# A change to a kernel

A Trainium2 kernel in Tile. Each change is traced through the code before it is run; then its result is given, and at the end why.

## The inputs

From the reference program:

~~~python
D_MODEL = 1024
BATCH = 1
SEQ = 512
DEPTH = 2
N_META = 16
DN_HEADS = 4
DN_DK = 128
DN_DV = 128
DN_KEY = DN_HEADS * DN_DK
DN_VAL = DN_HEADS * DN_DV
CONV_W = 4
CHUNK = 64
SA_HEADS = 8
SA_DH = 64
SA_W = SA_HEADS * SA_DH
IDX_HEADS = 8
IDX_DH = 64
K_MAX = 256
Q_BLOCK = 128
ROPE_THETA = 10000.0
MIX_W = DN_VAL + SA_W
N_GROUPS = 4
EXP_PER_GROUP = 8
N_EXPERTS = N_GROUPS * EXP_PER_GROUP
TOP_K_IN_GROUP = 2
D_EXPERT = 256
DEEPNORM_ALPHA = (2.0 * DEPTH) ** 0.25
DEEPNORM_BETA = (8.0 * DEPTH) ** -0.25
SPLIT_SIZES = (DN_KEY, DN_KEY, DN_VAL, DN_VAL, DN_HEADS, DN_HEADS,
               SA_W, SA_W, SA_W, IDX_HEADS * IDX_DH, IDX_DH, IDX_HEADS)
SPLIT_POINTS = tuple(int(s) for s in np.cumsum(SPLIT_SIZES)[:-1])
D_IN_PROJ = int(sum(SPLIT_SIZES))
VALUE_COLS = (2, 8)
kernel_name = 'hybrid_deltanet_dsa_hmoe'
F32 = jnp.float32
_drawn_inputs = setup_inputs
def setup_inputs(seed: int = 0) -> dict:
    key = jax.random.key(seed)
    ks = jax.random.split(key, 20)
    nrm = lambda k, shape, s: jax.random.normal(k, shape, F32) * s
    d_sc = D_MODEL ** -0.5
    col_scale = np.concatenate([np.full((s,), DEEPNORM_BETA if i in VALUE_COLS else 1.0, np.float32)
                                for i, s in enumerate(SPLIT_SIZES)])
    dt = jnp.exp(jax.random.uniform(ks[5], (DEPTH, DN_HEADS), F32, math.log(1e-3), math.log(1e-1)))
    return {
        'x': nrm(ks[0], (BATCH, SEQ, D_MODEL), 1.0),
        'meta_tokens': nrm(ks[1], (N_META, D_MODEL), 1.0),
        'w_in': nrm(ks[2], (DEPTH, D_MODEL, D_IN_PROJ), d_sc) * jnp.asarray(col_scale),
        'conv_w': nrm(ks[3], (DEPTH, CONV_W, 2 * DN_KEY + DN_VAL), CONV_W ** -0.5),
        'a_log': jnp.log(jax.random.uniform(ks[4], (DEPTH, DN_HEADS), F32, 1.0, 16.0)),
        'dt_bias': dt + jnp.log(-jnp.expm1(-dt)),
        'dn_norm_g': 1.0 + nrm(ks[6], (DEPTH, DN_DV), 0.02),
        'w_out': nrm(ks[7], (DEPTH, MIX_W, D_MODEL), MIX_W ** -0.5 * DEEPNORM_BETA),
        'ln1_g': 1.0 + nrm(ks[8], (DEPTH, D_MODEL), 0.02),
        'ln1_b': nrm(ks[9], (DEPTH, D_MODEL), 0.02),
        'w_grp': nrm(ks[10], (DEPTH, D_MODEL, N_GROUPS), d_sc),
        'b_grp': nrm(ks[11], (DEPTH, N_GROUPS), 0.01),
        'w_rtr': nrm(ks[12], (DEPTH, D_MODEL, N_EXPERTS), d_sc),
        'b_rtr': nrm(ks[13], (DEPTH, N_EXPERTS), 0.01),
        'w1': nrm(ks[14], (DEPTH, N_EXPERTS, D_MODEL, D_EXPERT), d_sc),
        'w3': nrm(ks[15], (DEPTH, N_EXPERTS, D_MODEL, D_EXPERT), d_sc),
        'w2': nrm(ks[16], (DEPTH, N_EXPERTS, D_EXPERT, D_MODEL), D_EXPERT ** -0.5 * DEEPNORM_BETA),
        'ln2_g': 1.0 + nrm(ks[17], (DEPTH, D_MODEL), 0.02),
        'ln2_b': nrm(ks[18], (DEPTH, D_MODEL), 0.02),
    }
def setup_inputs(seed=0):
    import zlib
    import numpy as np
    out = dict(_drawn_inputs(seed))
    spreads = {}
    factors = {'dn_norm_g': 8.0, 'b_grp': 5.812, 'b_rtr': 6.286}
    for name, (base, spread) in spreads.items():
        noise = np.random.default_rng([zlib.crc32(name.encode()), seed]).standard_normal(out[name].shape)
        drawn = base * np.exp(spread * noise) if base else spread * noise
        out[name] = __import__('jax').numpy.asarray(drawn.astype(out[name].dtype))
    for name, factor in factors.items():
        out[name] = (out[name] * factor).astype(out[name].dtype)
    return out
~~~

## The kernel

This version passes the check below. Parts that the changes do not touch are left out, as marked.

~~~python
import math
from contextlib import ExitStack
import concourse.bass as bass
import concourse.tile as tile
from concourse import mybir
from concourse.bass import ds
from concourse._compat import with_exitstack
F32 = mybir.dt.float32
F32R = mybir.dt.float32r
BF = mybir.dt.bfloat16
I32 = mybir.dt.int32
AF = mybir.ActivationFunctionType
OP = mybir.AluOpType
AX = mybir.AxisListType
PSUM = bass.MemoryType.PSUM
DRAM = bass.MemoryType.DRAM
P = 128
T = 528
NT = 5
OFF = [0, 16, 144, 272, 400]
CNT = [16, 128, 128, 128, 128]
D = 1024
KT = 8
HALF = 264
DEPTH = 2
ALPHA = (2.0 * DEPTH) ** 0.25
BIG = 4096.0
NEG = -1e30
GONE = -3e38
LEVELS = [2, 4, 8, 16, 32, 64]
C_ID, C_TRI, C_MD, C_MC, C_L1, C_LV = 0, 128, 256, 384, 512, 640
C_IOTA = C_LV + 128 * len(LEVELS)
C_AE = C_IOTA + 64
C_TOK = C_AE + 32
C_PAR = C_TOK + 5
C_ST = C_PAR + 1
N_CST = C_ST + 128
def _mm(nc, out, lhsT, rhs, start=True, stop=True):
    nc.tensor.matmul(out, lhsT=lhsT, rhs=rhs, start=start, stop=stop)
@with_exitstack
def trunk(ctx, tc, a, out, dbg=None, depth=DEPTH, stop=None):
    nc = tc.nc
    dbg = dbg or {}
    def dump(name, ap):
        if name in dbg:
            nc.sync.dma_start(dbg[name], ap)
    cpool = ctx.enter_context(tc.tile_pool(name="consts", bufs=1))
    upool = ctx.enter_context(tc.tile_pool(name="units", bufs=12))
    wpool = ctx.enter_context(tc.tile_pool(name="weights", bufs=2))
    tpool = ctx.enter_context(tc.tile_pool(name="temps", bufs=8))
    mpool = ctx.enter_context(tc.tile_pool(name="mats", bufs=2))
    spool = ctx.enter_context(tc.tile_pool(name="small", bufs=2))
    psA = ctx.enter_context(tc.tile_pool(name="psA", bufs=2, space=PSUM))
    psB = ctx.enter_context(tc.tile_pool(name="psB", bufs=2, space=PSUM))
    psC = ctx.enter_context(tc.tile_pool(name="psC", bufs=2, space=PSUM))
    dpool = ctx.enter_context(tc.tile_pool(name="dram", bufs=1, space=DRAM))
    def unit(name, dt=F32):
        return upool.tile([P, 4 * T], dt, name=name, tag="u")
    def temp(name):
        return tpool.tile([P, T + 3], F32, name=name, tag="t")
    def pa(name, w=512):
        t = psA.tile([P, 512], F32, name=name, tag="a")
        return t
    def pb(name):
        return psB.tile([P, 1024], F32, name=name, tag="b")
    def pc(name):
        return psC.tile([P, 512], F32, name=name, tag="c")
    h = cpool.tile([P, NT, D], F32, name="h")
    nc.sync.dma_start(h[:16, 0, :], a["meta"])
    for t in range(1, NT):
        nc.sync.dma_start(h[:, t, :], a["x"][(t - 1) * P:t * P])
    cst = cpool.tile([P, N_CST], F32, name="cst")
    nc.sync.dma_start(cst, a["cst"])
    ident = cst[:, C_ID:C_ID + P]
    tri = cst[:, C_TRI:C_TRI + P]
    maskd = cst[:, C_MD:C_MD + P]
    maskc = cst[:, C_MC:C_MC + P]
    rope = cpool.tile([P, 2, T], F32, name="rope")
    nc.sync.dma_start(rope, a["rope"])
    ones = cpool.tile([P, P], F32, name="ones")
    nc.vector.memset(ones, 1.0)
    mhalf = cpool.tile([P, 24], F32, name="mhalf")
    nc.vector.memset(mhalf, -0.5)
    phalf = cpool.tile([P, 24], F32, name="phalf")
    nc.vector.memset(phalf, 0.5)
    onesb = cpool.tile([P, P], BF, name="onesb")
    nc.vector.memset(onesb, 1.0)
    trib = cpool.tile([P, P], BF, name="trib")
    nc.vector.tensor_copy(trib, cst[:, C_ST:C_ST + P])
    def bcast(src, l, n, name, pool=spool):
        t = pool.tile([P, n], F32, name=name)
        nc.sync.dma_start(t, bass.AP(tensor=src.tensor, offset=src.offset + l * n, ap=[[0, P], [1, n]]))
        return t
    def row_bcast(src, l):
        t = wpool.tile([P, D], F32, name="lnrow", tag="wr", bufs=3)
        nc.sync.dma_start(t, bass.AP(tensor=src.tensor, offset=src.offset + l * D, ap=[[0, P], [1, D]]))
        return t
    def rpow(dst, src, expo, w, n=P):
        nc.gpsimd.tensor_tensor(dst, src, expo[:n, :w], op=OP.pow)
    def layer_norm(t, g, b):
        n = CNT[t]
        st = spool.tile([P, 2, 6], F32, name="bst")
        for i in range(2):
            nc.vector.bn_stats(st[:n, i, :], h[:n, t, i * 512:(i + 1) * 512])
        mv = spool.tile([P, 4], F32, name="mv")
        nc.vector.bn_aggr(mv[:n, 0:2], st[:n])
        nc.vector.tensor_scalar(mv[:n, 2:3], mv[:n, 1:2], 1e-5, None, op0=OP.add)
        rpow(mv[:n, 3:4], mv[:n, 2:3], mhalf, 1, n)
        nc.vector.scalar_tensor_tensor(h[:n, t, :], h[:n, t, :], mv[:n, 0:1], g[:n], op0=OP.subtract, op1=OP.mult)
        nc.vector.scalar_tensor_tensor(h[:n, t, :], h[:n, t, :], mv[:n, 3:4], b[:n], op0=OP.mult, op1=OP.add)
    def transposed(t, emit):
        n = CNT[t]
        for j in range(2):
            p = pa("tp")
            for k in range(4):
                nc.tensor.transpose(p[:, k * P:k * P + n], h[:n, t, (4 * j + k) * P:(4 * j + k + 1) * P],
                                    ident[:n, :n])
            emit(j, p.rearrange("p (k c) -> p k c", k=4)[:, :, :n])
    def split(hi, lo, src, lo_engine):
        nc.scalar.copy(hi, src)
        lo_engine.tensor_tensor(lo, src, hi, op=OP.subtract)
    for l in range(depth):
        tiles_q = range(NT) if l + 1 < DEPTH else range(1, NT)
        hh = [unit(f"hh{j}", F32R) for j in range(2)]
        hl = [unit(f"hl{j}", F32R) for j in range(2)]
        for t in range(NT):
            def emit(j, p, t=t):
                sl = (slice(None), slice(None), slice(OFF[t], OFF[t] + CNT[t]))
                hi = hh[j].rearrange("p (k c) -> p k c", k=4)[sl]
                lo = hl[j].rearrange("p (k c) -> p k c", k=4)[sl]
                split(hi, lo, p, nc.vector)
            transposed(t, emit)
        cw = spool.tile([P, 48], F32, name="cw")
        nc.sync.dma_start(cw, a["conv"][l])
        ng = spool.tile([P, 1], F32, name="ng")
        nc.sync.dma_start(ng, a["ng"][l])
        alog = bcast(a["alog"], l, 4, "alog")
        dtb = bcast(a["dtb"], l, 4, "dtb")
        def project(ct, evac, m=P):
            raw = wpool.tile([P, D], F32, name="wr", tag="wr", bufs=3)
            nc.sync.dma_start(raw[:, :KT * m], a["w_in"][l, ct][:, :KT * m])
            hi = wpool.tile([P, D], F32R, name="wh", tag="wh")
            lo = wpool.tile([P, D], F32R, name="wl", tag="wl")
            split(hi[:, :KT * m], lo[:, :KT * m], raw[:, :KT * m], nc.gpsimd)
            for half in range(2):
                p = pa("pj")[:, :HALF]
                c0 = half * HALF
                for k in range(KT):
                    xs = (k % 4) * T + c0
                    x_hi = hh[k // 4][:, xs:xs + HALF]
                    x_lo = hl[k // 4][:, xs:xs + HALF]
                    w_hi, w_lo = hi[:, k * m:(k + 1) * m], lo[:, k * m:(k + 1) * m]
                    _mm(nc, p[:m], w_hi, x_hi, start=(k == 0), stop=False)
                    _mm(nc, p[:m], w_hi, x_lo, start=False, stop=False)
                    _mm(nc, p[:m], w_lo, x_hi, start=False, stop=(k == KT - 1))
                evac(half, p)
        def project_to(ct, dst, scale=1.0, m=P):
            def evac(half, p):
                nc.scalar.activation(dst[:m, half * HALF:(half + 1) * HALF], p[:m], AF.Copy, scale=scale)
            project(ct, evac, m)
        def apply_rope(dst, raw, m=P):
            sw = temp("sw")
            for b in range(0, m, 64):
                nc.sync.dma_start(sw[b:b + 32, :T], raw[b + 32:b + 64, :T])
                nc.sync.dma_start(sw[b + 32:b + 64, :T], raw[b:b + 32, :T])
            nc.gpsimd.tensor_tensor(sw[:m, :T], sw[:m, :T], rope[:m, 1, :], op=OP.mult)
            nc.vector.tensor_tensor(dst[:m], raw[:m, :T], rope[:m, 0, :], op=OP.mult)
            nc.vector.tensor_tensor(dst[:m], dst[:m], sw[:m, :T], op=OP.add)
        misc = temp("misc")
        project_to(32, misc, 1.0, 80)
        kix = mpool.tile([P, T], F32, name="kix", bufs=1)
        apply_rope(kix, misc, 64)
        nc.sync.dma_start(kix[64:128, :], kix[0:64, :])
        sm = spool.tile([P, NT, 16], F32, name="sm")
        nc.gpsimd.memset(sm[:, 0, :], 0.0)
        p = pc("smp")
        for t in range(NT):
            n = CNT[t]
            nc.tensor.transpose(p[:n, t * 80:t * 80 + 80], misc[:80, OFF[t]:OFF[t] + n], ident[:80, :80])
        pv = p[:, :400].rearrange("p (t c) -> p t c", t=NT)[:, :, 64:80]
        nc.vector.tensor_copy(sm[:16, 0, :], pv[:16, 0, :])
        nc.vector.tensor_copy(sm[:, 1:, :], pv[:, 1:, :])
        wi = spool.tile([P, NT, 8], F32, name="wi")
        nc.vector.tensor_scalar(wi, sm[:, :, 0:8], 8.0 ** -0.5, None, op0=OP.mult)
        bt = sm[:, :, 8:12].rearrange("p t h -> p h t")
        at = sm[:, :, 12:16].rearrange("p t h -> p h t")
        G = 4 * NT
        def gate(name):
            return spool.tile([P, 4, NT], F32, name=name)
        def hb(v):
            return v[:, :, None].to_broadcast([P, 4, NT])
        beta = gate("beta")
        nc.scalar.activation(beta, bt, AF.Tanh, scale=0.5)
        nc.vector.tensor_scalar(beta, beta, 0.5, 0.5, op0=OP.mult, op1=OP.add)
        xa = gate("xa")
        nc.vector.tensor_tensor(xa, at, hb(dtb), op=OP.add)
        ea = gate("ea")
        nc.scalar.activation(ea, xa, AF.Abs)
        nc.scalar.activation(ea, ea, AF.Exp, scale=-1.0)
        den = gate("den")
        nc.vector.tensor_scalar(den, ea, 2.0, None, op0=OP.add)
        nc.vector.reciprocal(den, den)
        uu = gate("uu")
        nc.vector.tensor_tensor(uu, ea, den, op=OP.mult)
        u2 = gate("u2")
        nc.vector.tensor_tensor(u2, uu, uu, op=OP.mult)
        ser = gate("ser")
        nc.vector.tensor_scalar(ser, u2, 2.0 / 15, 2.0 / 13, op0=OP.mult, op1=OP.add)
        for c in (11, 9, 7, 5, 3, 1):
            nc.vector.tensor_tensor(ser, ser, u2, op=OP.mult)
            nc.vector.tensor_scalar(ser, ser, 2.0 / c, None, op0=OP.add)
        nc.vector.tensor_tensor(ser, ser, uu, op=OP.mult)
        sp = gate("sp")
        nc.vector.scalar_tensor_tensor(sp, xa, 0.0, ser, op0=OP.max, op1=OP.add)
        eal = spool.tile([P, 4], F32, name="eal")
        nc.scalar.activation(eal, alog, AF.Exp)
        g = gate("g")
        nc.vector.memset(g[:, :, 0:1], 0.0)
        nc.vector.scalar_tensor_tensor(g[:, :, 1:], sp[:, :, 1:], -1.0, hb(eal)[:, :, 1:], op0=OP.mult, op1=OP.mult)
        nc.vector.scalar_tensor_tensor(g[:16, :, 0:1], sp[:16, :, 0:1], -1.0, hb(eal)[:16, :, 0:1],
                                       op0=OP.mult, op1=OP.mult)
        gf = g.rearrange("p h t -> p (h t)")
# ... lines 223 to 228 left out
        nc.vector.tensor_tensor(ekd.rearrange("p h t -> p (h t)"), p[:, 32:32 + G], gc.rearrange("p h t -> p (h t)"),
                                op=OP.subtract)
        nc.scalar.activation(ekd, ekd, AF.Exp)
        egl = gate("egl")
        nc.scalar.activation(egl.rearrange("p h t -> p (h t)"), p[:, 32:32 + G], AF.Exp)
        egc = gate("egc")
        nc.scalar.activation(egc, gc, AF.Exp)
        qix = unit("qix")
        for j in range(4):
            raw = temp("raw")
            project_to(28 + j, raw, 0.125)
            apply_rope(qix[:, j * T:(j + 1) * T], raw)
        scores = unit("scores")
        def logit_tile(p, lhs, rhs, t, n):
            w = OFF[t] + CNT[t]
            if w <= 512:
                _mm(nc, p[:n, :w], lhs, rhs[:, :w])
                return p[:n, :w]
            for i in range(2):
                _mm(nc, p[:n, i * 512:i * 512 + HALF], lhs, rhs[:, i * HALF:(i + 1) * HALF])
            return p.rearrange("p (i c) -> p i c", i=2)[:n, :, :HALF]
        def like(x, t):
            w = OFF[t] + CNT[t]
            return x if w <= 512 else x.rearrange("p (i c) -> p i c", i=2)
        def index_scores(t):
            w, o = OFF[t] + P, OFF[t]
            sc = scores[:, (t - 1) * T:(t - 1) * T + w]
            for hd in range(8):
# ... lines 257 to 261 left out
                if hd == 0:
                    nc.vector.tensor_scalar(sc, r, wi[:, t, 0:1], None, op0=OP.mult)
                else:
                    nc.vector.scalar_tensor_tensor(sc, r, wi[:, t, hd:hd + 1], sc, op0=OP.mult, op1=OP.add)
            nc.vector.scalar_tensor_tensor(sc[:, o:], maskc, -1.0, sc[:, o:], op0=OP.mult, op1=OP.add)
        masks = unit("masks")
        m0 = mpool.tile([P, 16], F32, name="m0", bufs=1)
        def select_keys(t):
            w, o = OFF[t] + P, OFF[t]
            sc = scores[:, (t - 1) * T:(t - 1) * T + w]
            top = spool.tile([P, 8], F32, name="top")
            for r in range(16):
                nc.vector.max(top, sc)
                nc.vector.match_replace(out=sc, in_to_replace=top, in_values=sc, imm_value=GONE)
            mk = masks[:, (t - 1) * T:(t - 1) * T + w]
            nc.vector.tensor_scalar(mk, sc, -2e38, 1e30, op0=OP.is_ge, op1=OP.mult)
            nc.vector.tensor_tensor(mk[:, o:], mk[:, o:], maskc, op=OP.add)
# ... lines 279 to 292 left out
        vm = mpool.tile([P, 512], F32, name="vm", bufs=1)
# ... lines 294 to 304 left out
        hng = spool.tile([P, 1], F32, name="hng")
        nc.vector.tensor_scalar(hng, ng, 0.5, None, op0=OP.mult)
        for hd in range(4):
            dn = unit("dn")
            dk = unit("dk")
            nk = spool.tile([P, 2, NT], F32, name="nk")
            rk = spool.tile([P, 2, NT], F32, name="rk")
# ... lines 312 to 338 left out
            Bc = spool.tile([P, 3, NT], F32, name="Bc")
# ... lines 340 to 348 left out
            def evac_z(half, p):
                s = slice(half * HALF, (half + 1) * HALF)
                nc.scalar.activation(zth[:, s], p, AF.Tanh, scale=0.5)
                nc.vector.tensor_scalar(zraw[:, s], p, hng, None, op0=OP.mult)
# ... lines 353 to 355 left out
            S = None
            for t in range(NT):
# ... lines 358 to 368 left out
                dec = mpool.tile([P, P], F32, name="dec", bufs=3)
# ... lines 370 to 372 left out
                qe = mpool.tile([P, P], F32, name="qe", bufs=3)
# ... lines 374 to 378 left out
                LT = mpool.tile([P, P], F32, name="LT", bufs=3)
                AT = mpool.tile([P, P], F32, name="AT", bufs=3)
# ... lines 381 to 384 left out
                X = mpool.tile([P, P], F32, name="X", bufs=3)
                XT = mpool.tile([P, P], F32, name="XT", bufs=3)
# ... lines 387 to 391 left out
                for li, s in enumerate(LEVELS):
# ... lines 393 to 397 left out
                    Y = mpool.tile([P, P], F32, name="Y", bufs=3)
# ... lines 399 to 405 left out
                vnew = mpool.tile([P, P], F32, name="vnew", bufs=3)
                p2 = pc("vp")
                if t:
                    p = pc("wp")
                    _mm(nc, p[:, 0:n], kg(t)[:n], XT[:n, :n])
                    wT = mpool.tile([P, P], F32, name="wT", bufs=3)
# ... lines 412 to 417 left out
                if t in tiles_q:
# ... lines 419 to 422 left out
                    sc1 = spool.tile([P, 4], F32, name="sc1")
                    junk = mpool.tile([P, P], F32, name="junk", bufs=2)
# ... lines 425 to 431 left out
                    on = mpool.tile([P, P], F32, name="on", bufs=2)
# ... lines 433 to 437 left out
                if not last:
                    p = pc("sp")
                    _mm(nc, p[:, 0:P], kdv(t)[:n], vnew[:n])
                    Sn = mpool.tile([P, P], F32, name="S", bufs=4)
# ... lines 442 to 445 left out
                    S = Sn
        mh = [unit(f"mh{j}", F32R) for j in range(2)]
        ml = [unit(f"ml{j}", F32R) for j in range(2)]
        q0 = OFF[tiles_q[0]]
# ... lines 450 to 452 left out
        for t in tiles_q:
# ... lines 454 to 456 left out
            for pair in range(4):
                po = pc("po")
                for hd in (2 * pair, 2 * pair + 1):
# ... lines 460 to 463 left out
                    st = spool.tile([P, 3], F32, name="st", bufs=4)
# ... lines 465 to 475 left out
                    ptm = mpool.tile([P, P], F32, name="ptm", bufs=2)
# ... lines 477 to 481 left out
                    for tk in range(1, t + 1):
                        _mm(nc, po[hp:hp + 64, :n], vk[:, tk - 1, hd * 64:hd * 64 + 64], pt[:, (tk - 1) * P:tk * P],
                            start=False, stop=(tk == t))
                s = slice(pair * T + o, pair * T + o + n)
                split(mh[1][:, s], ml[1][:, s], po[:, :n], nc.vector)
        if "mixT" in dbg:
            for j in range(2):
                nc.sync.dma_start(dbg["mixT"][j], mh[j].bitcast(F32))
                nc.sync.dma_start(dbg["mixT"][2 + j], ml[j].bitcast(F32))
            return
        woh, wol = [], []
        for j in range(4):
            woh.append(unit(f"woh{j}", F32R))
            wol.append(unit(f"wol{j}", F32R))
            for i in range(2):
                raw = wpool.tile([P, D], F32, name="wr", tag="wr", bufs=3)
                nc.sync.dma_start(raw, a["w_out"][l, 2 * j + i])
                split(woh[j][:, i * D:(i + 1) * D], wol[j][:, i * D:(i + 1) * D], raw,
                      nc.vector if i else nc.gpsimd)
        lng, lnb = (row_bcast(a["ln1" + nm], l) for nm in ("_g", "_b"))
        wr = spool.tile([P, KT, 36], F32, name="wr36")
        nc.sync.dma_start(wr, a["w_r"][l])
        br = bcast(a["b_r"], l, 36, "br")
        lgt = spool.tile([P, NT, 36], F32, name="lgt", bufs=1)
        nc.gpsimd.memset(lgt[:, 0, :], 0.0)
        hs = dpool.tile([T - q0, D], F32, name=f"hs{l}")
        for t in tiles_q:
            n, o = CNT[t], OFF[t]
            p = pb("mo")
            for half in range(2):
                for k in range(KT):
                    s = slice((k % 4) * T + o, (k % 4) * T + o + n)
                    x_hi, x_lo = mh[k // 4][:, s], ml[k // 4][:, s]
                    ws = slice((k % 2) * D + half * 512, (k % 2) * D + half * 512 + 512)
                    w_hi, w_lo = woh[k // 2][:, ws], wol[k // 2][:, ws]
                    po = p[:n, half * 512:(half + 1) * 512]
                    _mm(nc, po, x_hi, w_hi, start=(k == 0), stop=False)
                    _mm(nc, po, x_hi, w_lo, start=False, stop=False)
                    _mm(nc, po, x_lo, w_hi, start=False, stop=(k == KT - 1))
            nc.vector.scalar_tensor_tensor(h[:n, t, :], h[:n, t, :], ALPHA, p[:n, :], op0=OP.mult, op1=OP.add)
            layer_norm(t, lng, lnb)
            nc.sync.dma_start(hs[o - q0:o - q0 + n, :], h[:n, t, :])
            hT = wpool.tile([P, KT, P], F32, name="hT", tag="wh")
            def emit(j, p, n=n, hT=hT):
                if j:
                    nc.vector.tensor_copy(hT[:, 4:8, :n], p)
                else:
                    nc.scalar.copy(hT[:, 0:4, :n], p)
            transposed(t, emit)
            p = pc("rt")
            for k in range(KT):
                _mm(nc, p[:n, 0:36], hT[:, k, :n], wr[:, k, :], start=(k == 0), stop=(k == KT - 1))
            nc.vector.tensor_tensor(lgt[:n, t, :], p[:n, 0:36], br[:n], op=OP.add)
            nc.scalar.mul(h[:n, t, :], h[:n, t, :], ALPHA)
        if "h1" in dbg and l == depth - 1:
            nc.sync.dma_start(dbg["h1"], hs)
            nc.sync.dma_start(dbg["lgt"], lgt)
        if stop == "h1" and l == depth - 1:
            return
        areas = [[unit("rta"), 0], [unit("rtb"), 0]]
        def rt(name, *shape, area=0):
            u, o = areas[area]
            w = NT * math.prod(shape)
            areas[area][1] = o + w
            v = u[:, o:o + w]
            if not shape:
                return v
            v = v.rearrange("p (t x) -> p t x", t=NT)
            if len(shape) == 2:
                v = v.rearrange("p t (a b) -> p t a b", a=shape[0])
            return v
        def first_max(x, m, name, w):
            eq = rt(name, w)
            key = rt(name + "k", w)
            nc.vector.tensor_tensor(eq, x, m[:, :, None].to_broadcast([P, NT, w]), op=OP.is_equal)
            nc.vector.tensor_tensor(key, eq, cst[:, None, C_IOTA:C_IOTA + w].to_broadcast([P, NT, w]), op=OP.mult)
            nc.vector.scalar_tensor_tensor(key, eq, 100.0, key, op0=OP.mult, op1=OP.subtract)
            kmax = rt(name + "m")
            nc.vector.tensor_reduce(kmax, key, axis=AX.X, op=OP.max)
            nc.vector.tensor_tensor(eq, key, kmax[:, :, None].to_broadcast([P, NT, w]), op=OP.is_equal)
            return eq
        gl = lgt[:, :, 0:4]
        gm = rt("gm")
        nc.vector.tensor_reduce(gm, gl, axis=AX.X, op=OP.max)
        og1 = first_max(gl, gm, "og1", 4)
        ge = rt("ge", 4)
        nc.vector.tensor_tensor(ge, gl, gm[:, :, None].to_broadcast([P, NT, 4]), op=OP.subtract)
        nc.scalar.activation(ge, ge, AF.Exp)
        gs = rt("gs")
        nc.vector.tensor_reduce(gs, ge, axis=AX.X, op=OP.add)
        gp = rt("gp")
        nc.vector.reciprocal(gp, gs)
        el = rt("el", 4, 8)
        for gi in range(4):
            nc.vector.tensor_tensor(el[:, :, gi, :], lgt[:, :, 4 + 8 * gi:12 + 8 * gi],
                                    og1[:, :, gi:gi + 1].to_broadcast([P, NT, 8]), op=OP.mult)
        ig = rt("ig", 8)
        nc.vector.tensor_reduce(ig, el.rearrange("p t g j -> p t j g"), axis=AX.X, op=OP.add)
        m1 = rt("m1")
        nc.vector.tensor_reduce(m1, ig, axis=AX.X, op=OP.max)
        o1 = first_max(ig, m1, "o1", 8)
        ig2 = rt("ig2", 8)
        nc.vector.scalar_tensor_tensor(ig2, o1, NEG, ig, op0=OP.mult, op1=OP.add)
        m2 = rt("m2")
        nc.vector.tensor_reduce(m2, ig2, axis=AX.X, op=OP.max)
        o2 = first_max(ig2, m2, "o2", 8)
        gates = spool.tile([P, NT, 2], F32, name="gates")
        e2 = rt("e2")
        nc.vector.tensor_tensor(e2, m2, m1, op=OP.subtract)
        nc.scalar.activation(e2, e2, AF.Exp)
        dn_ = rt("dn_")
        nc.vector.tensor_scalar(dn_, e2, 1.0, None, op0=OP.add)
        nc.vector.reciprocal(dn_, dn_)
        nc.vector.tensor_tensor(gates[:, :, 0], gp, dn_, op=OP.mult)
        nc.vector.tensor_tensor(gates[:, :, 1], gates[:, :, 0], e2, op=OP.mult)
        O = [rt(f"O{i}", 4, 8) for i in range(2)]
        Ob = spool.tile([P, NT, 32], BF, name="Ob")
        for i, oi in enumerate((o1, o2)):
            for gi in range(4):
                nc.vector.tensor_tensor(O[i][:, :, gi, :], oi, og1[:, :, gi:gi + 1].to_broadcast([P, NT, 8]),
                                        op=OP.mult)
            if 0 not in tiles_q:
                nc.vector.memset(O[i][:, 0, :, :], 0.0)
        Of = [x.rearrange("p t g j -> p t (g j)") for x in O]
        nc.vector.tensor_tensor(Ob, Of[0], Of[1], op=OP.add)
        p = pc("rank")
        for t in tiles_q:
            n = CNT[t]
            c = slice(t * 32, (t + 1) * 32)
            for tt in tiles_q:
                if tt < t:
                    _mm(nc, p[:n, c], onesb[:CNT[tt], :n], Ob[:CNT[tt], tt, :], start=(tt == tiles_q[0]), stop=False)
            _mm(nc, p[:n, c], trib[:n, :n], Ob[:n, t, :], start=(t == tiles_q[0]), stop=True)
        for t in tiles_q:
            n = CNT[t]
            _mm(nc, p[:, 160:192], onesb[:n, :], Ob[:n, t, :], start=(t == tiles_q[0]), stop=(t == NT - 1))
        rsum = rt("rsum", 32, area=1)
        cnt = spool.tile([P, 32], F32, name="cnt", bufs=1)
        nc.vector.tensor_copy(cnt, p[:, 160:192])
        nc.gpsimd.memset(rsum[:, 0, :], 0.0)
        if 0 in tiles_q:
            nc.vector.tensor_copy(rsum[:16, 0, :], p[:16, 0:32])
        nc.vector.tensor_copy(rsum[:, 1:, :], p[:, 32:160].rearrange("p (t e) -> p t e", t=4))
        rank = rt("rank", 2, area=1)
        tmp = rt("rtmp", 32, area=1)
        for i in range(2):
            nc.vector.tensor_tensor(tmp, Of[i], rsum, op=OP.mult)
            nc.vector.tensor_reduce(rank[:, :, i], tmp, axis=AX.X, op=OP.add)
        ptab = pc("ptab")
        tokc = cst[:, C_TOK:C_TOK + NT]
        first = True
        jobs = [(t, i) for t in tiles_q for i in range(2)]
        OV = [rt(f"OV{i}", 64, area=1) for i in range(2)]
        R = [rt(f"R{i}", 64, area=1) for i in range(2)]
        for i in range(2):
            nc.vector.tensor_tensor(R[i], cst[:, None, C_IOTA:C_IOTA + 64].to_broadcast([P, NT, 64]),
                                    rank[:, :, i:i + 1].to_broadcast([P, NT, 64]), op=OP.is_equal)
            tv = spool.tile([P, 2, NT], F32, name="tv")
            nc.vector.tensor_scalar(tv[:, 0, :], tokc, -BIG - q0, None, op0=OP.add)
            nc.vector.tensor_scalar(tv[:, 1, :], tokc, 2.0, i - BIG - 2.0 * q0, op0=OP.mult, op1=OP.add)
            ev = Of[i].rearrange("p t (e c) -> p t c e", c=2)
            tb = lambda j, w: tv[:, j, :, None].to_broadcast([P, NT, w])
            nc.vector.tensor_tensor(OV[i][:, :, 0:16], ev[:, :, 0, :], tb(0, 16), op=OP.mult)
            nc.vector.tensor_tensor(OV[i][:, :, 48:64], ev[:, :, 1, :], tb(0, 16), op=OP.mult)
            nc.vector.tensor_tensor(OV[i][:, :, 16:48], Of[i], tb(1, 32), op=OP.mult)
        for c in range(2):
            for ji, (t, i) in enumerate(jobs):
                n = CNT[t]
                _mm(nc, ptab[64 * c:64 * c + 64, 0:48], R[i][:n, t, :], OV[i][:n, t, 16 * c:16 * c + 48],
                    start=(ji == 0), stop=(ji == len(jobs) - 1))
        gix = spool.tile([P, 16], I32, name="gix", bufs=1)
        six = spool.tile([P, 32], I32, name="six", bufs=1)
        for c in range(2):
            s = slice(64 * c, 64 * c + 64)
            nc.vector.tensor_scalar(gix[s], ptab[s, 32 * c:32 * c + 16], BIG, None, op0=OP.add)
            sx = spool.tile([P, 32], F32, name="sx", bufs=1)
            nc.vector.tensor_scalar(sx[s], ptab[s, 16 - 16 * c:48 - 16 * c], BIG, 2.0, op0=OP.add, op1=OP.mult)
            nc.vector.tensor_scalar(six[s], sx[s], float(c), None, op0=OP.add)
        Y = dpool.tile([4 * (T - q0), 512], F32, name=f"Y{l}")
        scat = []
        def expert_math(xT, wa, wb, w2, idx):
            p1 = pa("h13")
            for k in range(KT):
                w = (wa if k < 4 else wb)[:, (k % 4) * 512:(k % 4 + 1) * 512]
                for c in range(2):
                    _mm(nc, p1[64 * c:64 * c + 64, 0:256], xT(k), w[:, 256 * c:256 * c + 256],
                        start=(k == 0), stop=(k == KT - 1))
            th = mpool.tile([P, P], F32, name="mth", tag="X", bufs=3)
            nc.scalar.activation(th, p1[:, 0:P], AF.Tanh, scale=0.5)
            hid = mpool.tile([P, P], F32, name="hid", tag="XT", bufs=3)
            nc.vector.scalar_tensor_tensor(hid, th, 1.0, p1[:, 0:P], op0=OP.add, op1=OP.mult)
            nc.vector.scalar_tensor_tensor(hid, hid, 0.5, p1[:, P:2 * P], op0=OP.mult, op1=OP.mult)
            p2 = pc("hidT")
            nc.tensor.transpose(p2[:, 0:P], hid, ident)
            hidT = mpool.tile([P, P], F32, name="hidT", tag="Y", bufs=3)
            nc.vector.tensor_copy(hidT, p2[:, 0:P])
            p3 = pc("yp2")
            for f in range(2):
                for c in range(2):
                    _mm(nc, p3[64 * c:64 * c + 64, :], hidT[:, 64 * f:64 * f + 64],
                        w2[:, f * D + 512 * c:f * D + 512 * c + 512], start=(f == 0), stop=(f == 1))
            ys = tpool.tile([P, T + 3], F32, name="ys", tag="t")[:, 0:512]
            nc.scalar.copy(ys, p3)
            st = nc.gpsimd.indirect_dma_start(
                out=Y[:, :], out_offset=bass.IndirectOffsetOnAxis(ap=idx, axis=0), in_=ys, in_offset=None,
                bounds_check=4 * (T - q0) - 1, oob_is_err=False)
            for s in scat:
                tc.declare_no_dep(st.ins, s.ins, reason="rows of other tokens")
            scat.append(st)
        def transpose_rows(xe, xT):
            for j in range(2):
                p = pb("xtp")
                for k in range(4):
                    nc.tensor.transpose(p[:, k * P:(k + 1) * P], xe[:, (4 * j + k) * P:(4 * j + k + 1) * P], ident)
                dst = xT[:, 4 * j:4 * j + 4, :].rearrange("p k c -> p (k c)")
                if j:
                    nc.vector.tensor_copy(dst, p[:, 0:512])
                else:
                    nc.scalar.copy(dst, p[:, 0:512])
        for pair in range(16):
            xe = wpool.tile([P, D], F32, name="xe", tag="wr", bufs=3)
            nc.gpsimd.memset(xe, 0.0)
            nc.gpsimd.indirect_dma_start(
                out=xe[:, :], out_offset=None, in_=hs[:, :],
                in_offset=bass.IndirectOffsetOnAxis(ap=gix[:, pair:pair + 1], axis=0),
                bounds_check=T - q0 - 1, oob_is_err=False)
            xT = wpool.tile([P, KT, P], F32, name="xT", tag="wl")
            transpose_rows(xe, xT)
            for c in range(2):
                e = 2 * pair + c
                wts = []
                for j in range(3):
                    w = unit(f"we{j}")
                    src = a["w13"][l, e][:, j * 2048:(j + 1) * 2048] if j < 2 else a["w2"][l, e]
                    nc.sync.dma_start(w[:, 0:2048], src)
                    wts.append(w)
                expert_math(lambda k: xT[:, k, 64 * c:64 * c + 64], *wts, six[:, e:e + 1])
        lng, lnb = (row_bcast(a["ln2" + nm], l) for nm in ("_g", "_b"))
        Yt = Y[:, :].rearrange("(t r) c -> t (r c)", r=4)
        for t in tiles_q:
            n, o = CNT[t], OFF[t]
            y = unit("y")
            nc.sync.dma_start(y[:n, 0:2048], Yt[o - q0:o - q0 + n, :])
            for i in range(2):
                nc.vector.scalar_tensor_tensor(h[:n, t, :], y[:n, i * D:(i + 1) * D], gates[:n, t, i:i + 1],
                                               h[:n, t, :], op0=OP.mult, op1=OP.add)
            layer_norm(t, lng, lnb)
            if l == DEPTH - 1:
                nc.sync.dma_start(out[o - 16:o - 16 + n, :], h[:n, t, :])
        if "h2" in dbg and l == depth - 1:
            for t in tiles_q:
                nc.sync.dma_start(dbg["h2"][OFF[t]:OFF[t] + CNT[t]], h[:CNT[t], t, :])
def _consts():
    import numpy as np
    i = np.arange(P)
    c = np.zeros((P, N_CST), np.float32)
    c[:, C_ID:C_ID + P] = np.eye(P)
    c[:, C_TRI:C_TRI + P] = i[:, None] <= i[None, :]
    c[:, C_MD:C_MD + P] = np.where(i[None, :] >= i[:, None], 0.0, NEG)
    c[:, C_MC:C_MC + P] = np.where(i[None, :] <= i[:, None], 0.0, -NEG)
    c[:, C_L1:C_L1 + P] = (i[None, :] == i[:, None] + 1) & (i[:, None] % 2 == 0)
    for li, s in enumerate(LEVELS):
        b = i // s
        c[:, C_LV + li * P:C_LV + (li + 1) * P] = (b[:, None] == b[None, :] + 1) & (b[None, :] % 2 == 0)
    c[:, C_IOTA:C_IOTA + 64] = np.arange(64)
    c[:, C_AE:C_AE + 32] = np.arange(32) * 64
    for t in range(NT):
        c[:, C_TOK + t] = OFF[t] + i
    c[:, C_ST:C_ST + P] = i[:, None] < i[None, :]
    f = np.float32
    inv = f(1.0) / (f(10000.0) ** (np.arange(0, 64, 2, dtype=f) / f(64)))
    ang = np.arange(T, dtype=f)[:, None] * inv[None, :]
    ang = np.concatenate([ang, ang], -1)
    cos, sin = np.cos(ang).T, np.sin(ang).T.copy()
    sin[:32] *= -1
    rope = np.stack([np.concatenate([cos, cos]), np.concatenate([sin, sin])], 1).astype(f)
    return c, np.ascontiguousarray(rope)
_SPLIT = (512, 512, 512, 512, 4, 4, 512, 512, 512, 512, 64, 8)
def pack(x, meta_tokens, w_in, conv_w, a_log, dt_bias, dn_norm_g, w_out, ln1_g, ln1_b,
         w_grp, b_grp, w_rtr, b_rtr, w1, w3, w2, ln2_g, ln2_b):
    import numpy as np
    ac = np.ascontiguousarray
    cst, rope = _consts()
    pts = np.cumsum((0,) + _SPLIT)
    col = {n: w_in[:, :, pts[i]:pts[i + 1]] for i, n in
           enumerate(("dq", "dk", "dv", "dz", "db", "da", "sq", "sk", "sv", "iq", "ik", "iw"))}
    main = np.concatenate([col[n] for n in ("dq", "dk", "dv", "dz", "sq", "sk", "sv", "iq")], 2)
    main = main.reshape(2, KT, P, 32, P).transpose(0, 3, 2, 1, 4).reshape(2, 32, P, D)
    rest = np.concatenate([col[n] for n in ("ik", "iw", "db", "da")], 2)
    rest = rest.reshape(2, KT, P, 80).transpose(0, 2, 1, 3).reshape(2, 1, P, KT * 80)
    rest = np.concatenate([rest, np.zeros((2, 1, P, D - KT * 80), np.float32)], 3)
    w13 = np.stack([w1.reshape(2, 32, KT, P, 2, P), w3.reshape(2, 32, KT, P, 2, P)], 5)
    return {
        "x": ac(x[0]), "meta": ac(meta_tokens),
        "w_in": ac(np.concatenate([main, rest], 1)),
        "conv": ac(conv_w.reshape(2, 4, 12, P).transpose(0, 3, 2, 1).reshape(2, P, 48)),
        "alog": ac(a_log), "dtb": ac(dt_bias), "ng": ac(dn_norm_g.reshape(2, P, 1)),
        "w_out": ac(w_out.reshape(2, KT, P, D)),
        "ln1_g": ac(ln1_g), "ln1_b": ac(ln1_b), "ln2_g": ac(ln2_g), "ln2_b": ac(ln2_b),
        "w_r": ac(np.concatenate([w_grp, w_rtr], 2).reshape(2, KT, P, 36).transpose(0, 2, 1, 3)),
        "b_r": ac(np.concatenate([b_grp, b_rtr], 1)),
        "w13": ac(w13.transpose(0, 1, 3, 2, 4, 5, 6).reshape(2, 32, P, 4096)),
        "w2": ac(w2.reshape(2, 32, 2, P, D).transpose(0, 1, 3, 2, 4).reshape(2, 32, P, 2048)),
        "cst": cst, "rope": rope,
    }
def kernel(**inputs):
    import numpy as np
    import concourse.bacc as bacc
    from concourse.bass_utils import run_bass_kernel_spmd
    arrays = pack(**{k: np.asarray(v) for k, v in inputs.items()})
    nc = bacc.Bacc("TRN2", target_bir_lowering=False, num_devices=1)
    aps = {k: nc.dram_tensor(k, v.shape, mybir.dt.from_np(v.dtype), kind="ExternalInput").ap()
           for k, v in arrays.items()}
    out = nc.dram_tensor("out", (512, D), F32, kind="ExternalOutput").ap()
    with tile.TileContext(nc) as tc:
        trunk(tc, aps, out)
    r = run_bass_kernel_spmd(nc, [arrays], core_ids=[0])
    return r.results[0]["out"].reshape(1, 512, D)
~~~

## The check

Each version is built for the chip and then run in the instruction-level simulator with its race detector on. The run must end, and the outputs must be finite and agree with the reference within bounds. A version can fail by a data race, a semaphore race, a deadlock, NaN or inf, wrong values, a read of memory that it has not written, or a refusal by the build. The simulator fills memory that was never written with NaN and refuses most reads of bytes that still belong to an earlier tile. Tile gives a tile its slot at its first write; tiles of one tag take their slots in the order in which the code first writes them, while other ready work may be reordered; a deadlock over slots is found when the kernel is built. The race detector takes semaphore waits and drains, with what follows from them, as order. Queue order serves between TensorE's matmuls and transposes, except in the row-tile case below; on another engine it does not order a compute instruction's write after an earlier compute instruction's read, whatever the distance. It also counts as data races, when nothing orders them, two engines on one PSUM bank and 32-partition quadrant, reads included; two matmuls from different row tiles of one tiling mode into one bank and quadrant; and two Pool instructions in which different Q7 cores both read or both write the same 16 partitions, the cores being counted from each operand's start partition. A wait on an engine's compute instruction covers its earlier compute instructions. Most reads of SBUF or PSUM bytes last written under another tensor's name are refused, padding included.

## Change 1, to the kernel above

~~~diff
--- before.py
+++ after.py
@@ -34,7 +34,8 @@
 C_TOK = C_AE + 32
 C_PAR = C_TOK + 5
 C_ST = C_PAR + 1
-N_CST = C_ST + 128
+C_TH = C_ST + 128
+N_CST = C_TH + 8
 def _mm(nc, out, lhsT, rhs, start=True, stop=True):
     nc.tensor.matmul(out, lhsT=lhsT, rhs=rhs, start=start, stop=stop)
 @with_exitstack
@@ -657,6 +658,16 @@
             sx = spool.tile([P, 32], F32, name="sx", bufs=1)
             nc.vector.tensor_scalar(sx[s], ptab[s, 16 - 16 * c:48 - 16 * c], BIG, 2.0, op0=OP.add, op1=OP.mult)
             nc.vector.tensor_scalar(six[s], sx[s], float(c), None, op0=OP.add)
+        nb3 = spool.tile([P, 32, 8], F32, name="nb3", bufs=1)
+        nc.vector.tensor_tensor(nb3, cnt[:, :, None].to_broadcast([P, 32, 8]),
+                                cst[:, None, C_TH:C_TH + 8].to_broadcast([P, 32, 8]), op=OP.is_gt)
+        nb = spool.tile([P, 32], F32, name="nb", bufs=1)
+        nc.vector.tensor_reduce(nb, nb3, axis=AX.X, op=OP.add)
+        nx = spool.tile([P, 1], F32, name="nx", bufs=1)
+        nc.vector.tensor_reduce(nx, nb, axis=AX.X, op=OP.add)
+        nxi = spool.tile([P, 1], I32, name="nxi", bufs=1)
+        nc.vector.tensor_copy(nxi, nx)
+        n_extra = nc.values_load(nxi[0:1, 0:1], min_val=0, max_val=16)
         Y = dpool.tile([4 * (T - q0), 512], F32, name=f"Y{l}")
         scat = []
         def expert_math(xT, wa, wb, w2, idx):
@@ -716,6 +727,84 @@
                     nc.sync.dma_start(w[:, 0:2048], src)
                     wts.append(w)
                 expert_math(lambda k: xT[:, k, 64 * c:64 * c + 64], *wts, six[:, e:e + 1])
+        gtab = dpool.tile([1024 + P, 1], I32, name=f"gtab{l}")
+        stab = dpool.tile([1024 + P, 1], I32, name=f"stab{l}")
+        etab = dpool.tile([16, 64], I32, name=f"etab{l}")
+        with tc.If(n_extra > 0):
+            areas[:] = [[unit("rtc"), 0], [unit("rtd"), 0]]
+            none = spool.tile([P, 9], I32, name="none", bufs=1)
+            nc.vector.memset(none, 4096)
+            for tab in (gtab, stab):
+                nc.sync.dma_start(tab[:, :].rearrange("(p c) o -> p (c o)", p=P), none)
+            cum = [spool.tile([P, 32], F32, name=f"cum{i}", bufs=1) for i in range(2)]
+            nc.vector.tensor_copy(cum[0], nb)
+            ci = 0
+            for s in (1, 2, 4, 8, 16):
+                nc.vector.tensor_copy(cum[1 - ci][:, :s], cum[ci][:, :s])
+                nc.vector.tensor_tensor(cum[1 - ci][:, s:], cum[ci][:, s:], cum[ci][:, :32 - s], op=OP.add)
+                ci = 1 - ci
+            sb = cum[1 - ci]
+            blk = spool.tile([P, 16, 32], F32, name="blk", bufs=1)
+            nc.vector.tensor_tensor(blk, cum[ci][:, None, :].to_broadcast([P, 16, 32]),
+                                    cst[:, C_IOTA:C_IOTA + 16, None].to_broadcast([P, 16, 32]), op=OP.is_le)
+            eb = spool.tile([P, 16], F32, name="eb", bufs=1)
+            nc.vector.tensor_reduce(eb, blk, axis=AX.X, op=OP.add)
+            nc.vector.tensor_scalar(eb, eb, 31.0, None, op0=OP.min)
+            ebi = spool.tile([P, 16], I32, name="ebi", bufs=1)
+            nc.vector.tensor_copy(ebi, eb)
+            nc.sync.dma_start(etab[:, 0:1].rearrange("b o -> o b"), ebi[0:1, :])
+            nc.vector.tensor_tensor(sb, cum[ci], nb, op=OP.subtract)
+            for i in range(2):
+                tmp = rt(f"otmp{i}", 32)
+                nc.vector.tensor_tensor(tmp, Of[i], sb[:, None, :].to_broadcast([P, NT, 32]), op=OP.mult)
+                first = rt(f"ofst{i}")
+                nc.vector.tensor_reduce(first, tmp, axis=AX.X, op=OP.add)
+                slot = rt(f"oslt{i}")
+                nc.vector.scalar_tensor_tensor(slot, first, 64.0, rank[:, :, i], op0=OP.mult, op1=OP.add)
+                low = rt(f"olow{i}")
+                nc.vector.tensor_scalar(low, rank[:, :, i], 64.0, BIG, op0=OP.is_lt, op1=OP.mult)
+                nc.vector.scalar_tensor_tensor(slot, slot, -64.0, low, op0=OP.add, op1=OP.add)
+                sloti = spool.tile([P, NT], I32, name="sloti", bufs=2)
+                nc.vector.tensor_copy(sloti, slot)
+                tki = spool.tile([P, 2, NT], I32, name="tki", bufs=2)
+                nc.vector.tensor_scalar(tki[:, 0, :], tokc, -float(q0), None, op0=OP.add)
+                nc.vector.tensor_scalar(tki[:, 1, :], tokc, 4.0, 2.0 * i - 4.0 * q0, op0=OP.mult, op1=OP.add)
+                for t in tiles_q:
+                    n = CNT[t]
+                    for j, tab in enumerate((gtab, stab)):
+                        nc.gpsimd.indirect_dma_start(
+                            out=tab[:, :], out_offset=bass.IndirectOffsetOnAxis(ap=sloti[:n, t:t + 1], axis=0),
+                            in_=tki[:n, j, t:t + 1], in_offset=None, bounds_check=1023, oob_is_err=False)
+            with tc.For_i(0, n_extra, 1) as b:
+                er = spool.tile([1, 1], I32, name="er", bufs=1)
+                nc.sync.dma_start(er, etab[ds(b, 1), 0:1])
+                e = nc.values_load(er[0:1, 0:1], engines=(mybir.EngineType.SP,), min_val=0, max_val=31)
+                gi = spool.tile([P, 1], I32, name="gi", bufs=1)
+                si = spool.tile([P, 1], I32, name="si", bufs=1)
+                nc.vector.memset(gi, 4096)
+                nc.sync.dma_start(gi[0:64, :], gtab[ds(b * 64, 64), :])
+                for c in range(2):
+                    nc.sync.dma_start(si[64 * c:64 * c + 64, :], stab[ds(b * 64, 64), :])
+                sx = spool.tile([P, 1], F32, name="sx1", bufs=1)
+                nc.vector.tensor_copy(sx, si)
+                six1 = spool.tile([P, 1], I32, name="six1", bufs=1)
+                nc.vector.tensor_tensor(six1, sx, cst[:, C_PAR:C_PAR + 1], op=OP.add)
+                xe = wpool.tile([P, D], F32, name="xeo", tag="wr", bufs=3)
+                nc.gpsimd.memset(xe, 0.0)
+                nc.gpsimd.indirect_dma_start(
+                    out=xe[:, :], out_offset=None, in_=hs[:, :],
+                    in_offset=bass.IndirectOffsetOnAxis(ap=gi[:, 0:1], axis=0),
+                    bounds_check=T - q0 - 1, oob_is_err=False)
+                xT = wpool.tile([P, KT, P], F32, name="xTo", tag="wl")
+                transpose_rows(xe, xT)
+                wts = []
+                for j in range(3):
+                    w = unit(f"wo{j}")
+                    src = a["w13"][l, ds(e, 1), :, j * 2048:(j + 1) * 2048] if j < 2 else a["w2"][l, ds(e, 1), :, :]
+                    nc.sync.dma_start(w[:, 0:2048], src.rearrange("o p c -> p (o c)"))
+                    wts.append(w)
+                scat.clear()
+                expert_math(lambda k: xT[:, k, 0:64], *wts, six1[:, 0:1])
         lng, lnb = (row_bcast(a["ln2" + nm], l) for nm in ("_g", "_b"))
         Yt = Y[:, :].rearrange("(t r) c -> t (r c)", r=4)
         for t in tiles_q:
@@ -748,6 +837,8 @@
     for t in range(NT):
         c[:, C_TOK + t] = OFF[t] + i
     c[:, C_ST:C_ST + P] = i[:, None] < i[None, :]
+    c[:, C_TH:C_TH + 8] = 64 * np.arange(1, 9)
+    c[:, C_PAR] = i // 64
     f = np.float32
     inv = f(1.0) / (f(10000.0) ** (np.arange(0, 64, 2, dtype=f) / f(64)))
     ang = np.arange(T, dtype=f)[:, None] * inv[None, :]
~~~

### Trace

1. The hunks in order.
   - Constants: `C_TH` is added and `N_CST` goes from 1638 to 1646, widening `cst`.
   - After `six`: small-pool tiles `nb3`, `nb`, `nx`, `nxi`, and `n_extra` loaded into registers.
   - After the pair loop: DRAM tiles `gtab`, `stab`, `etab`. A `tc.If(n_extra > 0)` holds two units (`rtc`, `rtd`), more small tiles, scatters into the tables, and a `For_i` running one extra block per trip (tags `wr`, `wl`, `u`, `t`, `X`, `XT`, `Y`, and PSUM a, b, c).
   - `_consts`: columns `C_TH` and `C_PAR` are filled.

2. Constants. C_ST = 1408+64+32+5+1 = 1510, so C_TH = 1638 and N_CST = 1646. `pack` ships `cst` from `_consts` with the same N_CST, so the DMA shapes agree. Thresholds are 64, 128, ..., 512 and `C_PAR` is 0 for partitions 0–63, then 1.

3. Block counts. `cnt[:, :, None]` against the thresholds with `is_gt` gives one per full 64 exceeded: cnt 64 gives 0, 65 gives 1, 528 gives 8. `cnt` holds the same sum on all partitions because `onesb[:n, :]` has 128 columns. Is `max_val=16` safe? At most 1056 assignments exist, and an extra block needs at least 64 before it, so the sum is at most 16. `nxi` is written by a Vector copy before `values_load`; Tile supplies that wait.

4. Prefix sum. Five shifts toggle `ci` 0→1→0→1→0→1, leaving the inclusive sum in `cum[1]` and `sb` = `cum[0]`. `[:, :s]` and `[:, s:]` cover all 32 columns each trip. With one overflowing expert 5, cum is 0 for e<5 and 1 afterwards; block 0 counts entries <= 0, giving 5, the right expert. An unused block gives 32, clipped to 31. `sb` is overwritten only by the final subtraction.

5. Slots. For rank 64 with sb 0: slot = 0+64-64+0 = 0. For rank 10: 10-64+4096 = 4042, above `bounds_check=1023`, hence dropped. Could a kept slot exceed 1023? Block at most 15, offset at most 63, giving 1023. The table initialisation covers 128×9 = 1152 rows, the full `1024 + P`. Each kept slot is owned by one token, so no index within `bounds_check` repeats in a scatter.

6. Loop. b=0 reads rows 0–63; b=15 reads 960–1023. `gi` is memset to 4096 on all partitions, then rows 0–63 are loaded, so the upper half gathers nothing and `xe` stays zero there. `si` is filled in both halves. `six1` = 4·tok+2i+(p//64), equal to the main path's `six` formula. Empty entries give 4096 or 4097, beyond the Y limit 2111. `etab` is read only in column 0, the column that was written.

7. Is the overflow scatter into Y unordered with the main scatters? `scat.clear()` comes before `expert_math`, so no no-dependence declaration is made against them, and Tile's DRAM tracking stays in force. The back edge of `For_i` is a full barrier. `e` is loaded on SP, and the weight DMAs that use it are issued by `nc.sync`. Units: `rta`, `rtb`, `rtc` and three weights make six of 12 slots, so no slot cycle shows. Operands are legal: GpSimd only memsets SBUF and issues DMAs.

8. Space. The pools stay open for the whole kernel, and the tile allocation lines are largely printed, so the old total can be formed, per partition and padded to 32 bytes.
   - Constants: h 20480, cst 6560, rope 4224, ones 512, mhalf and phalf 192, onesb and trib 512. Sum 32480.
   - Units: 12 × 8448 = 101376.
   - Weights: 3×4096 + 2×4096 + 2×4096 = 28672.
   - Temps: 531×4 = 2124, padded to 2144; times 8 is 17152.
   - Mats: kix 2112, m0 64, vm 2048; nine names of three 512-byte buffers, 13824; junk, on, ptm 3072; S 2048. Sum 23168.
   Subtotal 202848.

9. The small pool before the change: bst 128, mv 64, cw 384, ng 64, alog 64, dtb 64, sm 640, wi 320; thirteen gates (with `gc`, whose line is unseen) at 192 each, 2496; eal, top, hng 192; nk, rk, Bc 384; sc1 64; st 128; wr36 2304; br 320; lgt 736; gates 128; Ob 640; cnt 128; tv 128; gix 64; six 128; sx 128. Sum 9696. Total before: 212544.

10. The Trainium skill's SBUF page gives 224 KiB active per partition on trn2 and about 208 KiB usable after the 16 KiB DMA-descriptor scratch, which is 212992. The version before the change leaves 448 bytes, consistent with its passing.

11. Growth. nb3 1024, nb 128, nx 32, nxi 32, none 64, cum0 and cum1 256, blk 2048, eb 64, ebi 64, sloti 64, tki 128, and er, gi, si, sx1, six1 160. Sum 4064, plus 32 for `cst`: 4096. New total 216640, which is 3648 above 212992. Does sharing rescue it? The new small tiles have their own names and no shared `tag`, so each gets its own slots; `bufs=1` is already counted. Without padding the old sum shrinks by only about a kilobyte, and the growth remains near 4 KB, so the excess persists. Left-out lines can only add to it.

12. Weighing. The arithmetic, bounds and ordering of the overflow path hold. The remaining risk inside it is the extra scatter into Y, closed by `scat.clear()`. The space total is met first, at build, and on every schedule; its one uncertainty is the exact usable limit, stated as approximate. The forecast is a build refusal for lack of SBUF space.

Verdict before the run: the build refuses it (chance of passing: 30 in 100).

### Result

The version was refused by the build.

~~~text
ValueError: Not enough space for pool "small" with 13.4375 kb per partition, max_allocated=0 in MemoryType.SB. There was 9.71875 kb per partition left
  Pool allocated at kernel.py:53
  line 888, in kernel: trunk(tc, aps, out)
~~~

## Trying a fix

Steps 8 to 11 found this. The message's 13.4375 kb is their 9696 + 4064 = 13760 bytes; the 9.71875 kb left is 9952, so 3808 must go. Moving `nb3` and `blk` into unit slots frees 3072, and one buffer for `wr36` frees 1152.

~~~diff
--- before.py
+++ after.py
@@ -501,5 +501,5 @@
                       nc.vector if i else nc.gpsimd)
         lng, lnb = (row_bcast(a["ln1" + nm], l) for nm in ("_g", "_b"))
-        wr = spool.tile([P, KT, 36], F32, name="wr36")
+        wr = spool.tile([P, KT, 36], F32, name="wr36", bufs=1)
         nc.sync.dma_start(wr, a["w_r"][l])
         br = bcast(a["b_r"], l, 36, "br")
@@ -659,5 +659,5 @@
             nc.vector.tensor_scalar(sx[s], ptab[s, 16 - 16 * c:48 - 16 * c], BIG, 2.0, op0=OP.add, op1=OP.mult)
             nc.vector.tensor_scalar(six[s], sx[s], float(c), None, op0=OP.add)
-        nb3 = spool.tile([P, 32, 8], F32, name="nb3", bufs=1)
+        nb3 = areas[0][0][:, 1024:1280].rearrange("p (e k) -> p e k", e=32)
         nc.vector.tensor_tensor(nb3, cnt[:, :, None].to_broadcast([P, 32, 8]),
                                 cst[:, None, C_TH:C_TH + 8].to_broadcast([P, 32, 8]), op=OP.is_gt)
@@ -745,5 +745,5 @@
                 ci = 1 - ci
             sb = cum[1 - ci]
-            blk = spool.tile([P, 16, 32], F32, name="blk", bufs=1)
+            blk = areas[1][0][:, 0:512].rearrange("p (b e) -> p b e", b=16)
             nc.vector.tensor_tensor(blk, cum[ci][:, None, :].to_broadcast([P, 16, 32]),
                                     cst[:, C_IOTA:C_IOTA + 16, None].to_broadcast([P, 16, 32]), op=OP.is_le)
~~~

The small pool falls by 4224 to 9536 bytes, 416 below the 9952 left. In `rta` the `rt` views end at column 830, before 1024; `rtd` has no other view. The second layer's `wr36` load must wait for the first layer's router matmuls, which depend on nothing later. The risk left is a fault in the `tc.If` and `For_i` code, which the refusal kept from being scheduled or run. Chance of passing: 66 in 100.

The patched version passed the check.

The pass confirms that the patched pool fits. By arithmetic each hunk is needed: the smallest, `nb3`, frees 1024 bytes against a margin of 416. The patched version was not run on a chip, and the result does not show whether the seed's counts entered `tc.If(n_extra > 0)`. The patch cures the fault for the check. It gives up loading the second layer's `wr36` before the first layer's router matmuls end. `cum0` and `cum1` could likewise move into `rtc`.

## Why change 1 failed

The builder's space check decides it: a pool must fit in what the other pools leave per partition. Each new name without a shared `tag` and without `offset=` takes its own slots, whatever the lifetimes of the tiles. `cst` also grew by 32 bytes in "consts", ahead of this pool. The kernel before the change therefore had 9984 bytes for its small pool of 9696, and that margin of 288 is what protected it.

On a chip. The build refuses this version, so no program exists and nothing reaches a chip.

The trace in hindsight. Steps 9 and 11 decided it: their two sums together give exactly the message's request.

Step 10 is false in "leaves 448 bytes": 288 were left. Step 11's "3648 above 212992" understates the shortfall, which is 3808. Both are off by 160. Step 8's sum recounts to 202848, so either the true limit lies 160 below 212992 or the other pools hold 160 more; nothing printed tells which.

Step 9 names only `gc` as unseen, but the allocation of `ekd`, which it also counts among the thirteen gates, is left out too. The exact match supports counting both as gates. The patched version passed with the overflow code of steps 3 to 7 in it, so no second fault showed. Whether the loop made a trip is not printed, so the pass alone does not prove steps 4 to 7, whose code lies mostly inside the `tc.If`.

To carry over. When a change adds tiles under new names to a pool in a nearly full SBUF, add up the pool with 32-byte padding and `bufs`, and compare it with what the other pools leave. Here a margin of 288 bytes met 4064 bytes of new tiles.
